# A change to a kernel

A Trainium2 kernel in raw Bass. Each change is traced through the code before it is run; then its result is given, and at the end why.

## The inputs

From the reference program:

~~~python
D_MODEL = 1024
BATCH = 1
SEQ = 1024
DEPTH = 1
SSM_GROUP = 16
SSM_STATE = 64
SSM_WIDTH = D_MODEL // 2
SSM_GROUPS = SSM_WIDTH // SSM_GROUP
HEAD_DIM = 64
ATTN_PATTERNS = ((128, 1), (512, 4), (2048, 16))
N_PATTERNS = len(ATTN_PATTERNS)
HEADS_PER_PATTERN = (D_MODEL // 2) // HEAD_DIM
N_ATTN_HEADS = N_PATTERNS * HEADS_PER_PATTERN
ATTN_WIDTH = N_ATTN_HEADS * HEAD_DIM
ATTN_OUT = HEADS_PER_PATTERN * HEAD_DIM
BLOCK = 128
N_IN = SSM_WIDTH + 3 * ATTN_WIDTH + 2 * D_MODEL
D_FF = 2816
CONV_WIDTH = 3
EPS = 1e-6
kernel_name = "hybrid_s5_dilated_attn_convffn"
_drawn_inputs = setup_inputs
def setup_inputs(seed: int = 0) -> dict:
    key = jax.random.key(seed)
    ks = jax.random.split(key, 24)
    f32 = jnp.float32
    def nrm(k, shape, scale):
        return jax.random.normal(k, shape, f32) * scale
    gp = (DEPTH, SSM_GROUPS, SSM_STATE)
    return {
        'x': nrm(ks[0], (BATCH, SEQ, D_MODEL), 1.0),
        'norm_mix_g': 1.0 + nrm(ks[1], (DEPTH, D_MODEL), 0.02),
        'w_in': nrm(ks[2], (DEPTH, D_MODEL, N_IN), D_MODEL ** -0.5),
        'ssm_lambda_re': -0.5 * jnp.exp(nrm(ks[3], gp, 0.05)),
        'ssm_lambda_im': jnp.broadcast_to(jnp.pi * jnp.arange(SSM_STATE, dtype=f32), gp) + nrm(ks[4], gp, 0.01),
        'ssm_log_dt': jax.random.uniform(ks[5], (DEPTH, SSM_GROUPS), f32, math.log(1e-3), math.log(1e-1)),
        'ssm_b_re': nrm(ks[6], (DEPTH, SSM_GROUPS, SSM_STATE, SSM_GROUP), (2 * SSM_GROUP) ** -0.5),
        'ssm_b_im': nrm(ks[7], (DEPTH, SSM_GROUPS, SSM_STATE, SSM_GROUP), (2 * SSM_GROUP) ** -0.5),
        'ssm_c_re': nrm(ks[8], (DEPTH, SSM_GROUPS, SSM_GROUP, SSM_STATE), SSM_STATE ** -0.5),
        'ssm_c_im': nrm(ks[9], (DEPTH, SSM_GROUPS, SSM_GROUP, SSM_STATE), SSM_STATE ** -0.5),
        'ssm_d': nrm(ks[10], (DEPTH, SSM_WIDTH), 1.0),
        'glu_w_val': nrm(ks[11], (DEPTH, SSM_WIDTH, D_MODEL), SSM_WIDTH ** -0.5),
        'glu_w_gate': nrm(ks[12], (DEPTH, SSM_WIDTH, D_MODEL), SSM_WIDTH ** -0.5),
        'q_norm_g': 1.0 + nrm(ks[13], (DEPTH, HEAD_DIM), 0.02),
        'k_norm_g': 1.0 + nrm(ks[14], (DEPTH, HEAD_DIM), 0.02),
        'w_attn_up': nrm(ks[15], (DEPTH, ATTN_OUT, D_MODEL), ATTN_OUT ** -0.5),
        'w_out': nrm(ks[16], (DEPTH, D_MODEL, D_MODEL), D_MODEL ** -0.5),
        'norm_ffn_g': 1.0 + nrm(ks[17], (DEPTH, D_MODEL), 0.02),
        'ffn_w_gate': nrm(ks[18], (DEPTH, D_MODEL, D_FF), D_MODEL ** -0.5),
        'ffn_w_up': nrm(ks[19], (DEPTH, D_MODEL, D_FF), D_MODEL ** -0.5),
        'ffn_conv_w': nrm(ks[20], (DEPTH, CONV_WIDTH, D_FF), CONV_WIDTH ** -0.5),
        'ffn_conv_b': nrm(ks[21], (DEPTH, D_FF), 0.01),
        'ffn_w_down': nrm(ks[22], (DEPTH, D_FF, D_MODEL), D_FF ** -0.5),
    }
def setup_inputs(seed=0):
    import zlib
    import numpy as np
    out = dict(_drawn_inputs(seed))
    spreads = {}
    factors = {'norm_mix_g': 6.747,
     'ssm_lambda_re': 8.0,
     'ssm_lambda_im': 2.804,
     'ssm_log_dt': 2.904,
     'ssm_b_re': 3.929,
     'ssm_b_im': 3.977,
     'ssm_c_re': 3.93,
     'ssm_c_im': 4.009,
     'q_norm_g': 8.0,
     'k_norm_g': 8.0,
     'norm_ffn_g': 3.701,
     'ffn_conv_b': 8.0}
    for name, (base, spread) in spreads.items():
        noise = np.random.default_rng([zlib.crc32(name.encode()), seed]).standard_normal(out[name].shape)
        drawn = base * np.exp(spread * noise) if base else spread * noise
        out[name] = __import__('jax').numpy.asarray(drawn.astype(out[name].dtype))
    for name, factor in factors.items():
        out[name] = (out[name] * factor).astype(out[name].dtype)
    return out
~~~

## The kernel

This version passes the check below. Parts that the changes do not touch are left out, as marked.

~~~python
from contextlib import ExitStack
import numpy as np
import concourse.bass as bass
from concourse import mybir
F32 = mybir.dt.float32
F32R = mybir.dt.float32r
ALU = mybir.AluOpType
ACT = mybir.ActivationFunctionType
P = 128
T = 1024
D = 1024
KC = D // P
HT = 512
DH = 64
HEADS = 8
HP = HEADS // 2
DIL = (1, 4, 16)
NPAT = len(DIL)
# ... lines 19 to 49 left out
        self.eng, self.sem, self.base, self.n = eng, sem, 0, 0
    def link(self, ins):
        self.n += 1
        ins.then_inc(self.sem, 1)
        self.eng.wait_ge(self.sem, self.base + self.n)
# ... lines 55 to 60 left out
def bass_hybrid_block(nc, xT, wblocks, wup, masks, consts, gmix, gffn, gqk, lam, bmat, cmat, dsk, cw, smallc, out):
    ctx = ExitStack()
    with ctx:
        def sem(name):
            return ctx.enter_context(nc.semaphore(name))
# ... lines 66 to 69 left out
        o_scr = nc.dram_tensor("o_scr", [HP, P, T], F32).ap()
# ... lines 71 to 118 left out
        with ExitStack() as s:
# ... lines 120 to 127 left out
            run_n = sb("run_n", [P, T])
            run_z = sb("run_z", [P, T])
            num = sb("num", [P, T])
            ab_h0 = sb("ab_h0", [P, 2, HT])
            t_num = sb("t_num", [P, 2, HT])
            t_z = sb("t_z", [P, HT])
# ... lines 134 to 136 left out
        with ExitStack() as s:
            sb = tensors(s)
            sb("over_a", [P, 9 * T + T + 2 * T + 4 * T + 4 * HT + HT])
            mask = [sb(f"mask{g}", [P, 2, 256]) for g in range(NPAT)]
# ... lines 141 to 157 left out
            ab = (ab_h0, ab_h1)
# ... lines 159 to 225 left out
            sb("over_t2", [P, 2 * T])
            dhi0 = sb("dhi0", [P, T], F32R)
            dlo0 = sb("dlo0", [P, T], F32R)
            x1r = sb("x1r", [P, KC, T])
            osb = sb("osb", [P, KC // 2, T])
            fhi = sb("fhi", [P, 2, T], F32R)
            flo = sb("flo", [P, 2, T], F32R)
            ff = sb("ff", [P, NF, T])
        dhi, dlo = (dhi0, whi[1]), (dlo0, wlo[1])
        stat = [hx[:], rtmp[:].rearrange("p a g k -> p (a g k)")]
        bank = [ctx.enter_context(nc.psum_tensor(f"bank{i}", [P, HT], F32)) for i in range(8)]
        b_proj, b_nb, b_s, b_t, b_o = bank[0:2], bank[2], bank[3:5], bank[5], bank[6:8]
        loaded = [sem(f"loaded{i}") for i in range(2)]
        hi_done, lo_done = sem("hi_done"), sem("lo_done")
        groups = sem("groups")
        gm_in, gq_in, gqk_done, xadd_done, gpre = (sem(x) for x in ("gm_in", "gq_in", "gqk_done", "xadd_done", "gpre"))
        const_in, cst_in, small_in, lam_in, x_in = sem("const_in"), sem("cst_in"), sem("small_in"), sem("lam_in"), [sem(f"x_in{i}") for i in range(KC)]
        dve_c, act_c, pool_c, waits = sem("dve_c"), sem("act_c"), sem("pool_c"), sem("waits")
        xsq_done, rs_done, ssx_done = sem("xsq_done"), sem("rs_done"), sem("ssx_done")
        prep_a, prep_b = sem("prep_a"), sem("prep_b")
        rot_done, rt_out = sem("rot_done"), sem("rt_out")
        rq_done, rden_done = sem("rq_done"), sem("rden_done")
        pev, sq_done, ss_done, rn_done, nrm_done = (sem(x) for x in ("pev", "sq_done", "ss_done", "rn_done", "nrm_done"))
        vt_done, vev_done = sem("vt_done"), sem("vev_done")
        s_done, smx_done, exp_done, t_done, tev, pv_done = (sem(x) for x in ("s_done", "smx_done", "exp_done", "t_done", "tev", "pv_done"))
# ... lines 251 to 257 stand in the diff
        zb_out = [sem(f"zb_out{i}") for i in range(2)]
        bc_in, tb_done, gt_done, gp_done = sem("bc_in"), sem("tb_done"), sem("gt_done"), sem("gp_done")
        tr_done, w1_done, kt_done, m_in = (sem(x) for x in ("tr_done", "w1_done", "kt_done", "m_in"))
        u_in, rt_in, v_done, state_done, y_done, y_ev, y_out = (
            sem(x) for x in ("u_in", "rt_in", "v_done", "state_done", "y_done", "y_ev", "y_out"))
        mm_zero = sem("mm_zero")
        y_in, ydu, yg_done, ysplit_hi, ysplit = [sem(f"y_in{i}") for i in range(HP)], sem("ydu"), sem("yg_done"), sem("ysplit_hi"), sem("ysplit")
        sga_done, sgt_done, zb_in, z_done = (sem(x) for x in ("sga_done", "sgt_done", "zb_in", "z_done"))
        zs_hi, zs_lo = sem("zs_hi"), sem("zs_lo")
        t2_done, kt_ev, ln_done = sem("t2_done"), sem("kt_ev"), sem("ln_done")
        xr_in = [sem(f"xr_in{i}") for i in range(2)]
        x1_done, x1_out = sem("x1_done"), sem("x1_out")
        hx_done, hhi_done, h_lo = sem("hx_done"), sem("hhi_done"), sem("h_lo")
        cv_done, gelu_done, ff_done = (sem(x) for x in ("cv_done", "gelu_done", "ff_done"))
        gs_done, tap_done = sem("gs_done"), sem("tap_done")
        tsc_done, tadd_done, thi_done, tlo_done = (sem(x) for x in ("tsc_done", "tadd_done", "thi_done", "tlo_done"))
        t_in = [sem(f"t_in{i}") for i in range(2)]
        pair_in = [sem(f"pair_in{i}") for i in range(2)]
        hi_p, lo_p, prod = sem("hi_p"), sem("lo_p"), sem("prod")
        copied, cdone, s_added = sem("copied"), sem("cdone"), sem("s_added")
        ff_out, ff_in = [sem(f"ff_out{i}") for i in range(2)], [sem(f"ff_in{i}") for i in range(2)]
        acc_done = sem("acc_done")
        fs_lo, down_used, tile_done = sem("fs_lo"), sem("down_used"), sem("tile_done")
        x1r_in, out_ready, out_done = sem("x1r_in"), sem("out_ready"), sem("out_done")
        def fbank(p, w, h):
            return bank[4 * (1 - p) + 2 * w + h][:]
# ... lines 284 to 302 left out
        def natural(ap, g, h):
            dil = DIL[g]
            v = ap.rearrange("p (i r) -> p r i", r=dil)
            return half(ap, h).rearrange("p (r i) -> p r i", r=1) if dil == 1 else v[:, h * dil // 2:(h + 1) * dil // 2, :]
        def split2(ap, g):
            dil = DIL[g]
            return ap.rearrange("p (r i) -> p r i", r=1 if dil == 1 else dil // 2)
# ... lines 310 to 325 left out
        def _(sp_):
# ... lines 327 to 337 left out
            for g in range(NPAT):
# ... lines 339 to 373 left out
            sp_.wait_ge(pool_dma, 16 * HP)
            for q in range(HP - 1):
                if q == 2:
                    sp_.wait_ge(osplit, 1)
                sp_.dma_start(o_st[:, q % 2, :], o_scr[q]).then_inc(o_in[q], 16)
            load(B_E1 + 3, wup[1], 1, HT)
            sp_.wait_ge(o_ready, 2 * HP)
# ... lines 381 to 505 left out
        def _(pool):
            chain = Chain(pool, pool_c)
            def lo(n, par, cols=1024):
                pool.wait_ge(hi_done, n + 1)
                pool.tensor_tensor(wlo[par][:, 0:cols], raw[par][:, 0:cols], whi[par][:, 0:cols].bitcast(F32),
                                   ALU.subtract).then_inc(lo_done, 1)
            link, tt = chain.link, pool.tensor_tensor
            def cmul(dr, di, ar, ai, br, bi, tmp):
                link(tt(dr, ar, br, ALU.mult))
                link(tt(tmp, ai, bi, ALU.mult))
                link(tt(dr, dr, tmp, ALU.subtract))
                link(tt(di, ai, br, ALU.mult))
                link(tt(tmp, ar, bi, ALU.mult))
                link(tt(di, di, tmp, ALU.add))
            def ssm_powers():
                pool.wait_ge(prep_a, 2)
                link(tt(pr[:, 8], pr[:, 7], pr[:, 7], ALU.mult))
                link(pool.tensor_scalar(er[:, 1], pr[:, 8], -2.0, 1.0, ALU.mult, ALU.add))
# ... lines 524 to 535 left out
            def ssm_ratio():
                lr, li = lam_s[:, 0], lam_s[:, 1]
                pool.wait_ge(rden_done, 1)
                link(pool.tensor_scalar(pr[:, 9], er[:, 1], -1.0, None, ALU.add))
                link(tt(pr[:, 10], pr[:, 9], lr, ALU.mult))
                link(tt(pr[:, 11], ei[:, 1], li, ALU.mult))
                link(tt(pr[:, 10], pr[:, 10], pr[:, 11], ALU.add))
# ... lines 543 to 545 left out
                link(tt(pr[:, 11], pr[:, 11], pr[:, 9], ALU.subtract))
# ... lines 547 to 557 left out
            def seeds(hp):
                pool.wait_ge(prep_b, 2)
                pool.wait_ge(rt_out, 32 * hp + 1)
                chain.link(pool.tensor_copy(rt0[:, :, :, 1], seed[:, bass.ds(RSTEP * hp, RB)]))
# ... lines 562 to 573 left out
            def tb_table(it):
# ... lines 575 to 578 left out
                chain.link(pool.tensor_tensor(tb[:], cr, b0, ALU.mult))
                chain.link(pool.tensor_tensor(ttmp[:, :, 0:CH], ci, b1, ALU.mult))
                chain.link(pool.tensor_tensor(tb[:], tb[:], ttmp[:, :, 0:CH], ALU.add))
                pool.sem_inc(tb_done, 1)
            def c_table(it, dst, x, y, lo_, n, done):
# ... lines 584 to 586 left out
                chain.link(pool.tensor_tensor(dst[:], cr, c0, ALU.mult))
                chain.link(pool.tensor_tensor(ttmp[:, :, 0:n], ci, c1, ALU.mult))
                chain.link(pool.tensor_tensor(dst[:], dst[:], ttmp[:, :, 0:n], ALU.add))
                pool.sem_inc(done, 1)
            def g_table(it):
                c_table(it, gg, g_a, g_b, 0, CH + 1, gt_done)
            def gp_table(it):
                c_table(it, gp, g_c, g_d, 1, CH, gp_done)
            def qk_scale(n, g, b, gi):
                pool.wait_ge(rn_done, 4 * n + gi + 1)
                pool.wait_ge(pev, 2 * (b + gi // 2) + gi % 2 + 1)
                dst = by_residue((qn if gi < 2 else kn)[g][:, :], g, gi % 2)
                src = rn[:, gi % 2, :].rearrange("p (i r) -> p i r", r=DIL[g])
                pool.tensor_tensor(dst, dst, src, ALU.mult).then_inc(nrm_done, 1)
            def first():
                pool.memset(rt0[:, :, 0, 0], 1.0)
                pool.memset(rt0[:, :, 1, 0], 0.0)
                pool.sem_inc(rt_out, 1)
                pool.dma_start(cws[:], cw).then_inc(pool_dma, 16)
                pool.memset(er[:, 0], 1.0)
                pool.memset(ei[:, 0], 0.0)
                lo(0, 0)
                lo(1, 1)
                ssm_powers()
                ssm_ratio()
                lo(2, 0)
                ssm_tables()
# ... lines 614 to 619 stand in the diff
                    if n is not None and j % 4 == 0:
                        k = j // 4 + 1
# ... lines 622 to 638 stand in the diff
                    if n is None and j == 0:
                        lo(B_E1, 0)
                        pool.wait_ge(prep_b, 2)
                        tb_table(0)
                    if n is None and j == 4:
# ... lines 644 to 652 stand in the diff
            stage_a(pool, first, slot, ublock)
            def e1(it, last=False):
                b = B_E1 + 4 * it
                lo(b + 1, 1, HT)
                lo(b + 2, 0)
                if not last:
                    pool.wait_ge(kt_done, it + 1)
                    tb_table(it + 1)
                lo(b + 3, 1, HT)
                lo(b + 4, 0)
                if not last:
                    pool.wait_ge(y_done, 2 * it + 2)
                    g_table(it + 1)
                    gp_table(it + 1)
            lo(B_E1 + 2, 0, HT)
            lo(B_E1 + 3, 1, HT)
            pool.wait_ge(kt_done, 1)
            tb_table(1)
            lo(B_E1 + 4, 0)
            pool.wait_ge(y_done, 2)
            g_table(1)
            gp_table(1)
            with pool.Fori(1, 3) as it:
                chain.enter(it - 1, 9)
                e1(it)
            chain.leave(2)
            e1(3, last=True)
            pool.sem_inc(z_done, 2)
            with pool.Fori(0, KC) as m:
                chain.enter(m, 2)
# ... lines 683 to 685 left out
                for h in range(2):
                    pool.wait_ge(sga_done, 2 * m + h + 1)
                    pool.wait_ge(t2_done, 2 * m + h + 3)
                    chain.link(pool.tensor_tensor(t2[:, h, :], t2[:, h, :], sg2[:, h, :], ALU.mult))
                    pool.tensor_tensor(half(zt[:, m, :], h), t2[:, h, :], half(zb2[:], h), ALU.add).then_inc(z_done, 1)
            chain.leave(KC)
            def add_squares(k, p):
                pool.wait_ge(xsq_done, KC + 2 * k + 2)
                pool.wait_ge(acc_done, k)
                pool.tensor_tensor(ssq[:], ssq[:], sqb1[:, p, :], ALU.add).then_inc(acc_done, 1)
# ... lines 696 to 706 left out
            def rest(i, u, u_par):
                pool.wait_ge(hi_p, SLOTS * u + i)
                pool.tensor_tensor(piece[i][1], weights(u_par)[i], piece[i][0].bitcast(F32), ALU.subtract).then_inc(lo_p, 1)
# ... lines 710 to 717 left out
            def lo_down(n, par):
                pool.wait_ge(hi_done, n + 1)
                pool.tensor_tensor(dlo[par][:], raw[par][:], dhi[par][:].bitcast(F32), ALU.subtract).then_inc(lo_done, 1)
# ... lines 721 to 724 left out
        def _(pe):
            def mm3(ps, par, w0, k_list, hi, lo_, h, start, stop):
                for k in k_list:
                    c = w0(k)
                    a, b, x, y = whi[par][:, c:c + P], wlo[par][:, c:c + P], half(hi[:, k, :], h), half(lo_[:, k, :], h)
                    nc.tensor.matmul(ps, a, x, start=start and k == k_list[0], stop=False)
                    nc.tensor.matmul(ps, a, y, start=False, stop=False)
                    last = nc.tensor.matmul(ps, b, x, start=False, stop=stop and k == k_list[-1])
# ... lines 733 to 737 left out
            def sum_squares(n, gi):
                pe.wait_ge(sq_done, 4 * n + gi + 1)
                nc.tensor.matmul(b_nb[:], blk_ones, sq[:, gi % 2, :], start=True, stop=True).then_inc(ss_done, 1)
            def first():
# ... lines 742 to 744 left out
                for k in range(KC + LAG):
# ... lines 746 to 761 left out
                    if k == KC - 1:
                        pe.wait_ge(xadd_done, KC - 1)
                        for h, bk in enumerate((b_t, b_nb)):
# ... lines 765 to 789 left out
            def slot(n, g, b, a, ag, hp):
                par0 = {0: 0, 1: 1, 2: 0}.get(g)
                for j in range(12):
                    if n is None and j < 4:
                        quarter(B_U3, 1, j)
                    if n is None and j in GB0_STEPS:
                        quarter(B_E1, 0, GB0_STEPS.index(j))
                    if n is not None:
# ... lines 798 to 806 left out
                    if a is not None:
                        if j in (0, 1):
                            if j == 0:
                                pe.wait_ge(m_read, 2 * a + 1)
# ... lines 811 to 814 left out
                            for c in range(4):
                                last = nc.tensor.transpose(b_nb[:, c * P:(c + 1) * P], vt[:, (4 * j + c) * P:(4 * j + c + 1) * P], ident)
                            last.then_inc(vt_done, 1)
                    if n is not None and j in (2, 4, 6, 8):
# ... lines 819 to 824 left out
                    if a is not None and j in (9, 11):
                        h = (j - 9) // 2
                        pe.wait_ge(stat_done, 2 * a + h + 1)
                        if h:
                            pe.wait_ge(m_read, 2 * a + 2)
                        elif n is not None:
                            pe.wait_ge(ln_done, 4 * n + 4)
                        for s_ in range(4):
                            last = nc.tensor.transpose(b_nb[:, s_ * P:(s_ + 1) * P], stat[h][:, s_ * P:(s_ + 1) * P], ident)
                        last.then_inc(mt_done, 1)
                    if a is not None and j in (10, 11):
                        h = j - 10
                        if h:
                            pe.wait_ge(d_read, 2 * a + 2)
# ... lines 839 to 843 left out
                    if a is not None:
# ... lines 845 to 870 left out
                        if 2 <= j < 10:
                            s_ = j - 2
                            pe.wait_ge(exp_done, 8 * a + s_ + 1)
                            if s_ == 0:
                                pe.wait_ge(d_read, 2 * a + 1)
# ... lines 876 to 912 left out
            def chunk_outputs(it):
# ... lines 914 to 916 left out
                for sub in range(2):
                    for q4 in range(4):
                        gl = 4 * sub + q4
                        ps = bank[4 + sub][:, q4 * P:(q4 + 1) * P]
                        nc.tensor.matmul(ps, mm_[:, gl], uu[:, gl], start=True, stop=False)
                        nc.tensor.matmul(ps, gg[:, gl, 1:].rearrange("p n c -> p (n c)"), ww[:, gl], start=False, stop=False)
                        last = nc.tensor.matmul(ps, gp[:, gl].rearrange("p n c -> p (n c)"), wt[:, gl], start=False, stop=True)
# ... lines 924 to 930 left out
            def up(m, par, h):
                pe.wait_ge(zb_done, 2 * m + h + 1)
                mm3(bank[2 + h][:], par, cols, range(HP), ohi, olo, h, True, True).then_inc(groups, 1)
            def e1(it):
                for p in range(2):
# ... lines 936 to 950 left out
                    up(m, 1, 0)
                    up(m, 1, 1)
# ... lines 953 to 956 left out
            pe.wait_ge(d_read, 2 * 12 + 1)
# ... lines 958 to 963 left out
            for p in range(2):
                ready(B_E1 + 2 + p)
                up(p, p, 0)
                if p == 0:
                    pe.wait_ge(gpre, 2 * 1 + 1)
                up(p, p, 1)
# ... lines 970 to 1013 left out
            def ffn_chunk(ps, w, h, k):
                a, b, x, y = ffn_mm(w, h, k)
                nc.tensor.matmul(ps, a, x, start=k == 0, stop=False)
                nc.tensor.matmul(ps, a, y, start=False, stop=False)
                last = nc.tensor.matmul(ps, b, x, start=False, stop=k == KC - 1)
# ... lines 1019 to 1085 left out
            def down(idx, par, start=False, stop=False, free=None):
                ready(B_D + idx)
                for c in range(2):
                    pe.wait_ge(fs_lo, 2 * idx + c + 1)
                    for m in range(4):
                        for h in range(2):
# ... lines 1092 to 1099 left out
                            x, y, ps = half(fhi[:, c, :], h), half(flo[:, c, :], h), dbank(m, h)[:]
                            nc.tensor.matmul(ps, dhi[par][:, r], x, start=start and c == 0, stop=False)
                            nc.tensor.matmul(ps, dhi[par][:, r], y, start=False, stop=False)
                            last = nc.tensor.matmul(ps, dlo[par][:, r], x, start=False, stop=stop and c == 1)
# ... lines 1104 to 1106 left out
            for mh in range(2):
                i0 = 11 * mh
                down(i0, mh, start=True, free=mh)
                with pe.Fori(0, 4) as j:
                    for q in range(2):
                        down(i0 + 1 + 2 * j + q, (mh + 1 + q) % 2)
                down(i0 + 9, (mh + 1) % 2)
                down(i0 + 10, mh, stop=True)
        @block.scalar
        def _(act):
# ... lines 1117 to 1119 left out
            chain = Chain(act, act_c)
# ... lines 1121 to 1140 left out
            def rms(rs, banks, n):
                for h in range(2):
                    act.wait_ge(ssx_done, n + h + 1)
                    chain.link(act.activation(half(rs[:], h), banks[h][:], ACT.Ln, scale=1.0 / D, bias=epsc))
# ... lines 1145 to 1151 left out
            def rnorm(n, gi, free):
# ... lines 1153 to 1155 left out
                act.activation(rn[:, gi % 2, :], b_nb[:], ACT.Ln, scale=1.0 / DH, bias=epsc).then_inc(ln_done, 1)
# ... lines 1157 to 1163 left out
            def first():
# ... lines 1165 to 1168 left out
                rms(rs0, (b_t, b_nb), 0)
# ... lines 1170 to 1175 left out
                pass
            def reciprocal_z(hp, ag, h):
                nz = natural(run_z[:, :], ag, h)
                act.wait_ge(z_sum, 2 * hp + h + 1)
                chain.link(act.activation(nz, nz, ACT.Ln))
                act.activation(nz, nz, ACT.Exp, scale=-1.0).then_inc(rz_done, 1)
            def slot(n, g, b, a, ag, hp):
                for j in range(12):
                    if n is not None and j % 2 and j < 8:
                        square(n, g, b, j // 2)
                    if a is not None and 2 <= j < 10:
                        s_ = j - 2
                        act.wait_ge(t_done, 8 * a + s_ + 1)
                        src, dst = (x.rearrange("p (h q) -> p h q", h=2)[:, :, keys(ag, s_):] for x in (b_t[:], ptr[:, s_ % 2, :]))
                        act.activation(dst, src, ACT.Copy).then_inc(tev, 1)
                    if n is not None and j in (2, 4, 6, 8):
                        rnorm(n, (j - 2) // 2, True)
                    if a is not None and j in (0, 2, 4, 6):
                        act.wait_ge(smx_done, 4 * a + j // 2 + 1)
                        for s_ in (j, j + 1):
                            s0 = keys(ag, s_)
                            for x in range(2):
                                last = act.activation(sp[:, s_ % 4, x, s0:], sp[:, s_ % 4, x, s0:], ACT.Exp,
                                                      bias=negm[:, s_, x:x + 1], accum_out=den[:, s_, x:x + 1])
                            last.then_inc(exp_done, 1)
                    if a is not None and j == 8 and hp < HP - 1:
# ... lines 1202 to 1211 stand in the diff
                act.activation(half(zb[p][:], h), half(zb[p][:], h), ACT.Sigmoid).then_inc(sg_done, 1)
            def e1(it, first=False, last=False):
                if first:
                    act.wait_ge(u_out, 16 * HP + 1)
                else:
                    act.wait_ge(y_out, 16 * CH * it)
                for sub in range(2):
                    act.wait_ge(tr_done, 2 * it + sub + 1)
                    v = bank[4 + sub][:].rearrange("p (g s) -> p g s", s=P)
                    r = slice(4 * sub, 4 * sub + 4)
                    act.activation(w1[:, r], v, ACT.Copy)
                    act.activation(w1p[:, r, 0:NST], v[:, :, NST:], ACT.Copy)
                    act.activation(w1p[:, r, NST:], v[:, :, 0:NST], ACT.Copy, scale=-1.0).then_inc(w1_done, 1)
                if not first:
                    sigmoid_b(it, 0, 0)
                act.wait_ge(kt_done, it + 1)
                act.activation(kt[:, 0:4], bank[6][0:GC, :].rearrange("p (g s) -> p g s", s=P), ACT.Copy)
                act.activation(kt[:, 4:8], bank[7][0:GC, :].rearrange("p (g s) -> p g s", s=P), ACT.Copy).then_inc(kt_ev, 1)
                if first:
                    for h in range(2):
                        sigmoid_b(0, 1, h)
                else:
                    sigmoid_b(it, 0, 1)
                act.wait_ge(kt_ev, it + 1)
                if first:
                    act.wait_ge(mm_zero, 1)
# ... lines 1238 to 1257 left out
            reciprocal_z(HP - 1, NPAT - 1, 1)
# ... lines 1259 to 1387 left out
        def _(dve):
            V = nc.vector
            chain = Chain(dve, dve_c)
            link = chain.link
            TT = V.tensor_tensor
            def hi(n, par, cols=1024, need=None):
                dve.wait_ge(loaded[par], 16 * ring_use(n, par))
                if need is not None:
                    dve.wait_ge(groups, need)
                V.tensor_copy(whi[par][:, 0:cols], raw[par][:, 0:cols]).then_inc(hi_done, 1)
# ... lines 1398 to 1401 left out
            dve.sem_inc(m_read, 1)
            dve.sem_inc(d_read, 1)
# ... lines 1404 to 1418 left out
            link(V.tensor_scalar(pr[:, 3], pr[:, 2], 1.0 / two_pi, big, ALU.mult, ALU.add))
            link(V.tensor_scalar(pr[:, 3], pr[:, 3], -big, None, ALU.add))
            link(V.scalar_tensor_tensor(pr[:, 4], pr[:, 3], -c1, pr[:, 2], ALU.mult, ALU.add))
            link(V.scalar_tensor_tensor(pr[:, 4], pr[:, 3], -c2, pr[:, 4], ALU.mult, ALU.add))
            link(V.tensor_scalar(pr[:, 4], pr[:, 4], 3.1415925, -3.1415925, ALU.min, ALU.max))
            V.tensor_scalar(pr[:, 5], pr[:, 4], 0.5, None, ALU.mult).then_inc(prep_b, 1)
            link(TT(pr[:, 2], lr, lr, ALU.mult))
            link(TT(pr[:, 3], li, li, ALU.mult))
            link(TT(pr[:, 2], pr[:, 2], pr[:, 3], ALU.add))
            V.reciprocal(pr[:, 3], pr[:, 2]).then_inc(rden_done, 1)
            dve.wait_ge(gq_in, 16)
            V.tensor_scalar(gq[:, 0:1], gq[:, 0:1], gq[:, 1:2], DH ** -0.5, ALU.mult, ALU.mult).then_inc(gqk_done, 1)
            hi(0, 0)
            dve.wait_ge(gm_in, 16)
            for k in range(KC):
                dve.wait_ge(hhi_done, k + 1)
                V.scalar_tensor_tensor(hlo[:, k, :], x0[:, k, :], gm[:, k:k + 1], hhi[:, k, :].bitcast(F32),
                                       ALU.mult, ALU.subtract).then_inc(h_lo, 1)
                if k == 0:
                    hi(1, 1)
                    continue
                dve.wait_ge(xsq_done, k + 1)
                if k > 1:
                    dve.wait_ge(xadd_done, k - 1)
                acc = utmp[:].rearrange("p j k -> p (j k)")
                TT(acc, acc, (sq, rn)[k % 2][:].rearrange("p a t -> p (a t)"), ALU.add).then_inc(xadd_done, 1)
            hi(2, 0, need=2)
            def evict_u(hp, n, h):
                dve.wait_ge(groups, 2 * n + h + 1)
                if h == 0:
                    dve.wait_ge(u_out, 16 * hp + 1)
                TT(utmp[:].rearrange("p j k -> p k j")[:, h * NCH // 2:(h + 1) * NCH // 2, :],
# ... lines 1451 to 1484 stand in the diff
                if ag == NPAT - 1:
                    dve.sem_inc(z_sum, 1)
            def gate_in(it, p, h, bk=None):
                dve.wait_ge(groups, 2 * (B_E1 + (4 * it + 2 * p if not isinstance(it, int) or it else p)) + h + 1)
                if not isinstance(it, int) or it:
                    dve.wait_ge(zb_out[p], 16 * it)
                TT(half(zb[p][:], h), (bk or bank[h])[:], half(rs0[:], h), ALU.mult).then_inc(gpre, 1)
            def evict(g, b, gi, ps):
                dve.wait_ge(groups, 2 * (b + gi // 2) + gi % 2 + 1)
                dst = (qn[g], kn[g], vt)[gi // 2]
                src, rs = (x.rearrange("p (i r) -> p i r", r=DIL[g]) for x in (ps[:], half(rs0[:], gi % 2)))
                TT(by_residue(dst[:, :], g, gi % 2), src, rs, ALU.mult).then_inc(pev, 1)
            def first():
                dve.wait_ge(rs_done, 2)
                evict(0, 0, 0, b_proj[0])
                evict(0, 0, 1, b_proj[1])
                hi(3, 1, need=4)
                evict(0, 0, 2, b_s[0])
                evict(0, 0, 3, b_s[1])
                evict(0, 0, 4, b_o[0])
                evict(0, 0, 5, b_o[1])
                dve.wait_ge(prep_b, 2)
                dve.wait_ge(const_in, 16 * 2)
            def slot(n, g, b, a, ag, hp):
                par0 = {0: 0, 1: 1, 2: 0}.get(g)
                for j in range(12):
                    if n is not None and j % 4 == 0:
                        k = j // 4
                        hi(b + k + 1, (par0 + k + 1) % 2, need=2 * (b + k))
                    if a is not None and j < 2:
                        dve.wait_ge(vt_done, 2 * a + j + 1)
                        V.tensor_copy(vv[ag][:, 4 * j:4 * j + 4, :].rearrange("p c d -> p (c d)"), b_nb[:]).then_inc(vev_done, 1)
                    if a is not None and j in (0, 2, 4, 6):
                        if j == 0:
                            dve.wait_ge(mask_in[ag], 16 * (hp + 1))
                        dve.wait_ge(s_done, 4 * a + j // 2 + 1)
                        dve.sem_inc(waits, 1)
                        dve.wait_ge(h_lo, KC)
                        for s_ in (j, j + 1):
                            s0 = keys(ag, s_)
                            for x in range(2):
                                last = V.tensor_tensor_reduce(out=sp[:, s_ % 4, x, s0:], in0=b_s[x][:, 256 * (s_ % 2) + s0:256 * (s_ % 2) + 256],
                                                              in1=mask[ag][:, x, s0:], scale=1.0, scalar=-3e38, op0=ALU.add, op1=ALU.max,
# ... lines 1528 to 1535 stand in the diff
                        evict_u(hp, B_U3, j // 2 - 1)
                    if n is None and j == 4:
                        hi(B_E1 + 1, 1, need=2 * B_E1)
                    if a is not None and j in (8, 9):
                        h = j - 8
                        dve.wait_ge(exp_done, 8 * a + 4 * h + 4)
                        for i, x in enumerate((negm, den)):
                            last = V.tensor_copy(half(stat[h], i).rearrange("p (s h d) -> p s h d", h=2, d=DH),
                                                 x[:, 4 * h:4 * h + 4, :].unsqueeze(3).broadcast_to([P, 4, 2, DH]))
                        last.then_inc(stat_done, 1)
                    if g == 2 and j == 11 and hp < HP - 1:
                        hi(b + 4, 0, need=2 * (b + 3))
                    if n is None and j >= 10:
# ... lines 1549 to 1555 stand in the diff
                        link(V.tensor_copy(ohi[:, q, :], o_st[:, q % 2, :]))
                        TT(olo[:, q, :], o_st[:, q % 2, :], ohi[:, q, :].bitcast(F32), ALU.subtract).then_inc(osplit, 1)
                    hi(B_E1 + 2, 0, HT, need=2 * (B_E1 + 1))
            stage_a(dve, first, slot, ublock)
            dve.wait_ge(o_ready, 2 * HP)
            link(V.tensor_copy(ohi[:, HP - 1, :], num[:]))
            TT(olo[:, HP - 1, :], num[:], ohi[:, HP - 1, :].bitcast(F32), ALU.subtract).then_inc(osplit, 1)
            dve.wait_ge(osplit, HP)
            V.memset(mm_[:], 0.0).then_inc(mm_zero, 1)
            link(V.memset(zz[:, :, 0], 0.0))
            def gated(it, p, block):
                for h in range(2):
                    m = 2 * it + p
                    dve.wait_ge(sg_done, 2 * m + h + 3)
                    dve.wait_ge(groups, 2 * block + h + 1)
                    TT(half(zb[p][:], h), bank[2 + h][:], half(zb[p][:], h), ALU.mult).then_inc(zb_done, 1)
            def rotate(it):
                dve.wait_ge(rt_in, 32 * (it + 1))
                for sub in range(2):
                    dve.wait_ge(v_done, 2 * it + sub + 1)
                    r = slice(4 * sub, 4 * sub + 4)
                    v0, v1 = (bank[4 + 2 * sub + i][:].rearrange("p (g k) -> p g k", k=NCH) for i in range(2))
                    TT(ww[:, r], v0, rt[:, r, 0, 1:], ALU.mult)
                    link(TT(wt[:, r], v1, rt[:, r, 1, 1:], ALU.mult))
                    link(TT(ww[:, r], ww[:, r], wt[:, r], ALU.add))
            def scan(it):
                for gl in range(GB):
                    d = mag8[:].rearrange("p (b g) -> p b g", g=GB)[:, it][:, gl:gl + 1]
                    last = V.tensor_tensor_scan(zz[:, gl, 1:], d.broadcast_to([P, NCH - 1]), ww[:, gl, 0:NCH - 1], 0.0, ALU.mult, ALU.add)
# ... lines 1585 to 1587 left out
            def y_du(q):
                dve.wait_ge(y_in[q], 32)
                V.scalar_tensor_tensor(yraw[:, q, :], uraw[:, q, :], dsk_s[:, q:q + 1], yraw[:, q, :], ALU.mult, ALU.add).then_inc(ydu, 1)
            def y_lo(q):
                dve.wait_ge(ysplit_hi, q + 1)
                TT(ylo[:, q, :], gt[:, q % 2, :], yhi[:, q, :].bitcast(F32), ALU.subtract).then_inc(ysplit, 1)
# ... lines 1594 to 1618 left out
            with dve.Fori(1, 3) as it:
                chain.enter(it - 1, 5)
                e1(it)
            chain.leave(2)
# ... lines 1623 to 1629 left out
            def z_lo(k):
                dve.wait_ge(zs_hi, k + 1)
                TT(hlo[:, k, :], zt[:, k, :], hhi[:, k, :].bitcast(F32), ALU.subtract).then_inc(zs_lo, 1)
# ... lines 1633 to 1654 left out
            for m in range(KC):
# ... lines 1656 to 1663 left out
                for h in range(2):
                    dve.wait_ge(groups, G_F + 2 * m + h + 1)
                    TT(half(x1[:, m % XR, :], h), bank[2 * (m % 2) + h][:], half(xin[:, m % 2, :], h), ALU.add).then_inc(x1_done, 1)
# ... lines 1667 to 1669 left out
                V.scalar_tensor_tensor(quarter_of(m, 1), x1[:, m % XR, :].rearrange("p (h t) -> p h t", h=2), gf[:, m:m + 1],
                                       quarter_of(m, 0).bitcast(F32), ALU.mult, ALU.subtract).then_inc(h_lo, 1)
            link(V.memset(gbuf[:, :, 0:2], 0.0))
            def t_adds(c):
                dve.wait_ge(tsc_done, c + 1)
                b11, b12, b21, b22 = (tbuf[c % 2][:, i, h * HT:(h + 1) * HT] for i in range(2) for h in range(2))
                link(TT(b22, b22, b12, ALU.subtract))
                link(TT(b12, b12, b11, ALU.subtract))
                link(TT(b11, b11, b22, ALU.add))
                TT(b21, b21, b11, ALU.subtract).then_inc(tadd_done, 1)
            def t_lo(c):
                dve.wait_ge(thi_done, c + 1)
                for i in range(2):
                    last = TT(tlo[:, 2 * i:2 * i + 2, c, :], tbuf[c % 2][:, i, :].rearrange("p (h t) -> p h t", h=2),
                              thi[:, 2 * i:2 * i + 2, c, :].bitcast(F32), ALU.subtract)
                last.then_inc(tlo_done, 1)
            def s_adds(i2, p, first=False):
# ... lines 1687 to 1693 left out
                TT(st[:, S_1], w["A21"], w[I_A22], ALU.add).then_inc(s_added, 1)
                TT(st[:, S_3], w[I_A11], w["A21"], ALU.subtract).then_inc(s_added, 1)
                dve.wait_ge(s_added, 4 * u + 1)
                TT(st[:, S_2], st[:, S_1], w[I_A11], ALU.subtract).then_inc(s_added, 1)
                dve.wait_ge(s_added, 4 * u + 3)
                TT(st[:, S_4], w[I_A12], st[:, S_2], ALU.subtract).then_inc(s_added, 1)
            def conv(f2, p):
                w = conv_w(f2, p)
                dve.wait_ge(tap_done, 2 * f2 + p + 1)
                link(V.scalar_tensor_tensor(cv[:], gbuf[:, p, 1:T + 1], w[:, 1:2], cv[:], ALU.mult, ALU.add))
                V.scalar_tensor_tensor(cv[:], gbuf[:, p, 0:T], w[:, 0:1], cv[:], ALU.mult, ALU.add).then_inc(cv_done, 1)
# ... lines 1705 to 1720 left out
            def finish_unit(i2, p):
# ... lines 1722 to 1724 left out
                TT(up_t[:, 0], up_t[:, 0], pbank(I_A22), ALU.add).then_inc(cdone, 1)
# ... lines 1726 to 1728 left out
            def unit(i2, p, first=False, last=False):
# ... lines 1730 to 1740 left out
                TT(g[0], s1_t[:], pbank(I_A12), ALU.add).then_inc(cdone, 1)
# ... lines 1742 to 1744 left out
                TT(up_t[:, 0], s1_t[:], pbank(I_S2), ALU.add).then_inc(cdone, 1)
# ... lines 1746 to 1753 left out
                TT(g[1], up_t[:, 0], up_t[:, 1], ALU.add).then_inc(cdone, 1)
# ... lines 1755 to 1758 left out
                TT(g[1], g[1], pbank(I_S4), ALU.add).then_inc(cdone, 1)
# ... lines 1760 to 1763 left out
                TT(up_t[:, 0], up_t[:, 0], pbank(I_S3), ALU.add).then_inc(cdone, 1)
                dve.wait_ge(cdone, SLOTS * u + N_U3)
                TT(up_t[:, 1], up_t[:, 0], up_t[:, 1], ALU.add).then_inc(cdone, 1)
            def hi_down(n, par):
                dve.wait_ge(loaded[par], 16 * ring_use(n, par))
                V.tensor_copy(dhi[par][:], raw[par][:]).then_inc(hi_done, 1)
            def fsplit(idx, j2, c, first=False):
# ... lines 1771 to 1773 left out
                link(V.tensor_copy(fhi[:, c, :], src))
                TT(flo[:, c, :], src, fhi[:, c, :].bitcast(F32), ALU.subtract).then_inc(fs_lo, 1)
            def down(idx, j2, par, arrived):
# ... lines 1777 to 1800 left out
            with dve.Fori(1, NU // 2 - 1) as i2:
                chain.enter(i2 - 1, 6)
                for p in range(2):
                    unit(i2, p)
            chain.leave(NU // 2 - 2)
# ... lines 1806 to 1808 left out
            for mh in range(2):
                i0 = 11 * mh
                with dve.Fori(0, 5) as j:
                    chain.enter(j, 4)
                    for q in range(2):
                        down(i0 + 2 * j + q, 2 * j + q + 1, (mh + q + 1) % 2, ((q + 1) % 2, 32 * (j + q + 1)))
                chain.leave(5)
# ... lines 1816 to 1820 left out
                for m in range(4):
# ... lines 1822 to 1825 left out
                    for h in range(2):
                        if mh:
                            dve.wait_ge(out_done, 64)
                        TT(half(osb[:, m, :], h), dbank(m, h)[:], half(x1r[:, 4 * mh + m, :], h), ALU.add).then_inc(out_ready, 1)
                if mh == 0:
                    fsplit(11, 0, 1)
def bias_tables():
    i = np.arange(1, NPAT * HEADS + 1, dtype=np.float32)
    slopes = np.exp2(-8.0 * i / (NPAT * HEADS)).astype(np.float32).reshape(HEADS, NPAT).T
    q, k = np.arange(P)[:, None], np.arange(2 * P)[None, :]
    delta = q + P - k
    out = np.empty((NPAT, HEADS, P, 2 * P), np.float32)
# ... lines 1838 to 1844 left out
    return np.ascontiguousarray(out.reshape(NPAT, HP, 2, P, 2 * P).transpose(0, 1, 3, 2, 4))
# ... lines 1846 to 1848 left out
def kernel(**inputs):
# ... lines 1850 to 1853 left out
    aw = NPAT * HEADS * DH
    u_b = blocks(w_in[:, :SSM_W])
    qkv = blocks(w_in[:, SSM_W:SSM_W + 3 * aw]).reshape(3, NPAT, HP, P, D)
# ... lines 1857 to 1862 left out
    for hp in range(HP - 1):
# ... lines 1864 to 1910 left out
~~~

## The check

Each version is built for the chip and then run in the instruction-level simulator with its race detector on. The run must end, and the outputs must be finite and agree with the reference within bounds. A version can fail by a data race, a semaphore race, a deadlock, NaN or inf, wrong values, a read of memory that it has not written, or a refusal by the build. The simulator fills memory that was never written with NaN and refuses most reads of bytes that still belong to an earlier tile. The race detector takes semaphore waits and drains, with what follows from them, as order. Queue order serves between TensorE's matmuls and transposes, except in the row-tile case below; on another engine it does not order a compute instruction's write after an earlier compute instruction's read, whatever the distance. It also counts as data races, when nothing orders them, two engines on one PSUM bank and 32-partition quadrant, reads included; two matmuls from different row tiles of one tiling mode into one bank and quadrant; and two Pool instructions in which different Q7 cores both read or both write the same 16 partitions, the cores being counted from each operand's start partition. A wait on an engine's compute instruction covers its earlier compute instructions. Most reads of SBUF or PSUM bytes last written under another tensor's name are refused, padding included.

## Change 1, to the kernel above

~~~diff
--- before.py
+++ after.py
@@ -251,7 +251,7 @@
         mask_in = [sem(f"mask_in{g}") for g in range(NPAT)]
         mt_done, dt_done, m_read, d_read, ab_exp, merged, stat_done = (
             sem(x) for x in ("mt_done", "dt_done", "m_read", "d_read", "ab_exp", "merged", "stat_done"))
-        z_sum, rz_done = sem("z_sum"), sem("rz_done")
+        z_sum, rz_done, ab_in = sem("z_sum"), sem("rz_done"), sem("ab_in")
         o_ready, pool_dma, u_out = sem("o_ready"), sem("pool_dma"), sem("u_out")
         o_in, osplit = [sem(f"o_in{i}") for i in range(HP - 1)], sem("osplit")
         sg_done, zb_done = sem("sg_done"), sem("zb_done")
@@ -614,6 +614,19 @@
                 lo(3, 1)
                 for gi in range(4):
                     qk_scale(0, 0, 0, gi)
+            def rescale(ag, hp, h):
+                nm = natural(num[:, :], ag, h)
+                pool.wait_ge(ab_exp, hpc(hp, ag) + h + 1)
+                chain.link(pool.tensor_tensor(nm, nm, split2(ab[h][:, 0, :], ag), ALU.mult))
+            def weigh(a, ag, hp, h):
+                nm = natural(num[:, :], ag, h)
+                pool.wait_ge(d_read, 2 * a + h + 2)
+                pool.tensor_tensor(nm, nm, split2(t_num[:, h, :], ag), ALU.add).then_inc(merged, 1)
+            def normalise(ag, hp, h):
+                nm = natural(num[:, :], ag, h)
+                pool.wait_ge(merged, hpc(hp, ag) + h + 3)
+                pool.wait_ge(rz_done, 2 * hp + h + 1)
+                pool.tensor_tensor(nm, nm, natural(run_z[:, :], ag, h), ALU.mult).then_inc(o_ready, 1)
             def slot(n, g, b, a, ag, hp):
                 par0 = {0: 0, 1: 1, 2: 0}.get(g)
                 for j in range(12):
@@ -622,17 +635,20 @@
                         lo(b + k, (par0 + k) % 2)
                     if n is not None and j in (3, 5, 7, 9):
                         qk_scale(n, g, b, (j - 3) // 2)
+                    if a and ag == 0 and j == 0:
+                        weigh(a - 1, 2, hp - 1, 1)
+                        normalise(2, hp - 1, 1)
+                        pool.wait_ge(o_ready, 2 * hp)
+                        pool.dma_start(o_scr[hp - 1], num[:]).then_inc(pool_dma, 16)
                     if a is not None and ag > 0 and j in (10, 11):
                         h = j - 10
-                        nm = natural(num[:, :], ag, h)
-                        pool.wait_ge(ab_exp, hpc(hp, ag) + h + 1)
-                        chain.link(pool.tensor_tensor(nm, nm, split2(ab[h][:, 0, :], ag), ALU.mult))
-                        pool.wait_ge(d_read, 2 * a + h + 2)
-                        pool.tensor_tensor(nm, nm, split2(t_num[:, h, :], ag), ALU.add).then_inc(merged, 1)
-                        if ag == NPAT - 1:
-                            pool.wait_ge(merged, hpc(hp, ag) + h + 3)
-                            pool.wait_ge(rz_done, 2 * hp + h + 1)
-                            pool.tensor_tensor(nm, nm, natural(run_z[:, :], ag, h), ALU.mult).then_inc(o_ready, 1)
+                        rescale(ag, hp, h)
+                        if ag == 1 or n is None or h == 0:
+                            weigh(a, ag, hp, h)
+                        if ag == 2 and n is None:
+                            normalise(ag, hp, h)
+                        elif ag == 2 and h:
+                            normalise(ag, hp, 0)
                     if ag == 0 and j == 11 and hp < HP - 1:
                         seeds(hp)
                         rotations(1, 16)
@@ -644,9 +660,6 @@
                         lo(B_E1 + 1, 1)
                         g_table(0)
                         gp_table(0)
-                if n is not None and ag == NPAT - 1:
-                    pool.wait_ge(o_ready, 2 * hp + 2)
-                    pool.dma_start(o_scr[hp], num[:]).then_inc(pool_dma, 16)
             def hpc(hp, ag):
                 return 4 * hp + 2 * (ag - 1)
             pool.sem_inc(merged, 2)
@@ -1202,10 +1215,12 @@
                         act.dma_start(mask[ag][:], masks[ag, hp + 1]).then_inc(mask_in[ag], 16)
                     if a is not None and ag and j >= 10:
                         h = j - 10
-                        act.wait_ge(m_read, 2 * a + h + 2)
+                        act.wait_ge(ab_in, 4 * hp + 2 * (ag - 1) + h + 1)
                         act.activation(ab[h][:], ab[h][:], ACT.Exp).then_inc(ab_exp, 1)
-                        if ag == NPAT - 1 and (n is not None or h == 0):
-                            reciprocal_z(hp, ag, h)
+                        if ag == NPAT - 1 and h:
+                            reciprocal_z(hp, ag, 0)
+                    if a and ag == 0 and j == 1:
+                        reciprocal_z(hp - 1, NPAT - 1, 1)
             stage_a(act, first, slot, ublock)
             def sigmoid_b(it, p, h):
                 act.wait_ge(gpre, 4 * it + 2 * p + h + 1)
@@ -1451,34 +1466,41 @@
                    b_proj[h][:].rearrange("p (k j) -> p k j", j=CH), half(rs0[:], h).rearrange("p (k j) -> p k j", j=CH),
                    ALU.mult).then_inc(pev, 1)
             def ublock(hp, n):
-                for h in range(2):
-                    evict_u(hp, n, h)
+                a = 3 * hp + 1
+                merge_psum(a, 1, hp, 1)
+                evict_u(hp, n, 0)
+                merge_z(a, 1, hp, 1)
+                evict_u(hp, n, 1)
             def merge_max(a, ag, hp, h):
                 dve.wait_ge(mt_done, 2 * a + h + 1)
-                nn, ps, new = natural(run_n[:, :], ag, h), split2(b_nb[:], ag), split2(t_z[:], ag)
+                nn, ps = natural(run_n[:, :], ag, h), split2(b_nb[:], ag)
                 if ag == 0:
-                    if h == 0:
-                        dve.wait_ge(pool_dma, 16 * (hp + 1))
                     V.tensor_copy(nn, ps).then_inc(m_read, 1)
                     return
+                down, up = (split2(ab[h][:, i, :], ag) for i in range(2))
                 dve.wait_ge(merged, 4 * hp + 2 * (ag - 1) + h + 1)
                 dve.wait_ge(m_read, 2 * a + h + 1)
-                link(TT(new, ps, nn, ALU.min))
-                TT(split2(ab[h][:, 0, :], ag), new, nn, ALU.subtract)
-                TT(split2(ab[h][:, 1, :], ag), new, ps, ALU.subtract).then_inc(m_read, 1)
-                dve.wait_ge(m_read, 2 * a + h + 2)
-                link(V.tensor_copy(nn, new))
-            def merge_sums(a, ag, hp, h):
+                link(TT(up, nn, ps, ALU.subtract))
+                TT(nn, nn, ps, ALU.min).then_inc(m_read, 1)
+                link(V.tensor_scalar(down, up, -1.0, 0.0, ALU.mult, ALU.min))
+                V.tensor_scalar(up, up, 0.0, None, ALU.min).then_inc(ab_in, 1)
+            def merge_psum(a, ag, hp, h):
                 nm, nz = natural(num[:, :], ag, h), natural(run_z[:, :], ag, h)
                 dve.wait_ge(pv_done, 8 * a + 4 * h + 4)
                 dve.wait_ge(dt_done, 2 * a + h + 1)
                 if ag == 0:
+                    if h == 0:
+                        dve.wait_ge(pool_dma, 16 * (hp + 1))
                     V.tensor_copy(nm, split2(b_o[h][:], ag))
                     V.tensor_copy(nz, split2(b_t[:], ag)).then_inc(d_read, 1)
                     return
                 dve.wait_ge(ab_exp, 4 * hp + 2 * (ag - 1) + h + 1)
                 TT(t_num[:, h, :], b_o[h][:], ab[h][:, 1, :], ALU.mult)
                 TT(t_z[:], b_t[:], ab[h][:, 1, :], ALU.mult).then_inc(d_read, 1)
+            def merge_z(a, ag, hp, h):
+                if ag == 0:
+                    return
+                nz = natural(run_z[:, :], ag, h)
                 link(TT(nz, nz, split2(ab[h][:, 0, :], ag), ALU.mult))
                 dve.wait_ge(d_read, 2 * a + h + 2)
                 link(TT(nz, nz, split2(t_z[:], ag), ALU.add))
@@ -1528,8 +1550,14 @@
                                                               accum_out=mx[:, s_ % 2, x:x + 1])
                         link(last)
                         V.tensor_scalar(negm[:, j:j + 2, :], mx[:], -1.0, None, ALU.mult).then_inc(smx_done, 1)
+                    if a and ag < 2 and j == 0:
+                        merge_psum(a - 1, (ag + 2) % 3, hp - (ag == 0), 1)
+                    if a is not None and j == 11:
+                        merge_psum(a, ag, hp, 0)
                     if n is not None and j % 2:
                         evict(g, b, j // 2, b_proj[j // 2 % 2])
+                    if a and ag < 2 and j == 1:
+                        merge_z(a - 1, (ag + 2) % 3, hp - (ag == 0), 1)
                     if n is None and j == 0:
                         hi(B_E1, 0, need=2 * B_U3)
                     if n is None and j in (2, 4):
@@ -1549,7 +1577,11 @@
                         gate_in(0, 0, j - 10)
                     if a is not None and j >= 10:
                         merge_max(a, ag, hp, j - 10)
-                        merge_sums(a, ag, hp, j - 10)
+                    if a is not None and j == 11:
+                        merge_z(a, ag, hp, 0)
+                        if n is None:
+                            merge_psum(a, ag, hp, 1)
+                            merge_z(a, ag, hp, 1)
                 if n is None:
                     for q in range(HP - 1):
                         dve.wait_ge(o_in[q], 16)
~~~

### Trace

1. Hunks in order.
- Semaphores: `ab_in` is added.
- Pool helpers: `rescale`, `weigh` and `normalise` now hold the `num` merge, with `ab_exp`, `d_read`, `merged`, `rz_done` and `o_ready`.
- Pool slot: `weigh`/`normalise` of pattern 2, half 1, and the `o_scr` DMA move to j == 0 of the next ag == 0 slot. The tail DMA is removed.
- ACT slot: the exp waits on `ab_in`. `reciprocal_z` for half 0 moves to j == 11, and for half 1 to j == 1 of the next ag == 0 slot.
- DVE `ublock`: merges unit 3*hp+1, half 1, around the two evictions.
- DVE `merge_max`: writes up and down straight into `ab`. The old `merge_sums` is split into `merge_psum` (b_o, b_t, `d_read`) and `merge_z` (run_z).
- DVE slot: half 0 is merged at j == 11. Half 1 is deferred to j == 0/1 of the next slot if `ag < 2`, or merged in place if `n is None`.

2. `ab` arithmetic. run_n holds the negated max. The new min is min(nn, ps). With up = nn-ps, `down` is min(-(nn-ps), 0) = min(ps-nn, 0), which equals new-nn. `up` becomes min(nn-ps, 0), which equals new-ps. Both match the old values. `link(TT(up, nn, ps, ...))` finishes before nn is overwritten, and `link` on `down` finishes before `up` is rewritten in place. The last op carries `ab_in`, so it covers `down` as well.

3. `ab_in` counts. ACT waits for 4*hp + 2*(ag-1) + h + 1. DVE increments it once for each half with ag > 0, so hp=0, ag=1, h=0 gives 1 and hp=3, ag=2, h=1 gives 12+2+2 = 16. The counts agree. `m_read` is still incremented once per half, now on the min, after both reads of b_nb; the first read is linked and the second carries the increment. A PE transpose into b_nb after `m_read` is therefore ordered.

4. Is `ab[h]` overwritten while still in use? `merge_max` waits `merged` >= 4*hp+2*(ag-1)+h+1. With the initial 2, hp=1, ag=1, h=0 asks for 5, which is 2 (initial) + 2 (pattern 1) + 1 (pattern 2, half 0 of hp 0), so the Pool reader of ab[0] has finished. DVE's own reader of `ab[h][:, 0]` in `merge_z` is linked. That closes it.

5. Pool/ACT/DVE handshake in a pattern 2 slot. DVE j=10 does `merge_max(0)`. At j=11 it does `merge_psum(0)`, `merge_max(1)`, `merge_z(0)`. `merge_psum(0)` needs `ab_exp` for half 0, which ACT issues at j=10. ACT at j=11 waits for `ab_in` of half 1, then reaches `reciprocal_z(hp, 2, 0)`, which waits z_sum 2*hp+1; `merge_z(0)` supplies it. Pool h=0 does rescale and weigh. At hp=3 it also normalises, and the `rz_done` it waits for comes from ACT after DVE's `z_sum` and needs nothing later on Pool. There is no cycle here.

6. `num` reuse. In slot a=3, hp=1, Pool j=0 does weigh(2, 2, 0, 1), which waits d_read >= 4+1+2 = 7. DVE gives 1 initial + 2*3 = 7 once j=0's merge_psum(2, 2, 0, 1) has run. normalise waits merged >= 0+2+1+3 = 6 = 2+4. It also waits rz_done 2, which ACT supplies at j == 1 after DVE `merge_z` at j == 1. The DMA follows `o_ready` 2. At j=11 DVE waits pool_dma 16*2, which is cws plus this DMA, before overwriting `num`. run_z of half 1 is likewise read before that DMA. Closed.

7. Who merges each half 1? Tabulated by slot:
- ag=0, unit a=3hp: deferred, done in the slot of a+1 (ag=1, `ag < 2` true), with arguments (a, 0, hp).
- ag=2, hp<3: done in slot 3(hp+1), ag=0, with arguments (a-1, 2, hp-1).
- ag=1: the next slot has ag=2, so `if a and ag < 2` is false; only `ublock(hp, n)` can do it.
- a=11: in place, since n is None.

So every pattern 1 half 1 rests on a `ublock` call, the last of them for unit 10, hp=3.

8. Is DVE's `ublock` called for hp=3? `stage_a` is left out. The printed lines show where the u block of hp=3 goes. PE has `if n is None and j < 4: quarter(B_U3, 1, j)`, and DVE has `if n is None and j in (2, 4)` with `evict_u(hp, B_U3, j // 2 - 1)`. Both sit inside slot a=11. Blocks run 0..8 for q/k/v of one hp and 9 for u, and `hi(b + 4, 0, need=2 * (b + 3))` at g == 2 is limited to `hp < HP - 1`, the heads with a separate u block before the next hp. For hp=3, block B_E1 is instead prepared in slot a=11 by `hi(B_E1, 0, need=2 * B_U3)`. A `ublock(3, ...)` as well would compute and evict u a second time and raise `pev` twice more. So the printed lines indicate `ublock` for hp 0, 1, 2 only.

9. Following unit 10 with that. In slot a=10 (n=11, not None), DVE j=11 runs `merge_psum(10, 1, 3, 0)`, giving d_read = 1 + 20 + 1 = 22. Half 1 is not done, since n is not None. Slot a=11 has ag=2, so its j == 0 and j == 1 branches skip. No other printed line merges (10, 1).

10. Consequences. Pool in slot a=10, j=11 calls `weigh(a, ag, hp, h)` because ag == 1, and waits d_read >= 2*10+1+2 = 23. It stops there at 22. PE in slot a=11, at j=2 with s_=0, waits `d_read, 2 * a + 1` = 23 before the PV step, so it stops too. DVE can raise d_read to 23 only in `merge_psum(11, 2, 3, 0)` at j=11, and that first waits `pv_done, 8 * a + 4 * h + 4` = 92. Those PV results need PE beyond its wait. DVE also waits `merged` >= 4*3+2+0+1 = 15 in `merge_max(11, 2, 3, 0)`; 2 + 12 + 1 = 15 is met by (3, 1, 0), so that wait does not stop it. The cycle is PE on d_read 23 and DVE on pv_done, with Pool held behind the same count. PE's quarters of B_E1 also need `lo(B_E1, 0)`, which comes later on the stopped Pool queue.

11. Remaining place: t_z. `merge_psum` of half 1 rewrites t_z after `merge_z(0)`, whose read is linked. b_t and b_o of half 1 are held until d_read by PE's `2 * a + 1` wait. No earlier fault shows in slots 0 to 10.

12. Weighing. The arithmetic, the `ab_in` counts and the reuse of `num` all close. The missing half-1 merge of unit 10 is met on every schedule, provided the left-out `stage_a` does not call `ublock` for hp=3, which the U3 lines inside slot 11 speak against. The expected result is that the run stops in the last attention slot, with PE and Pool waiting for d_read 23.

Verdict before the run: it deadlocks (chance of passing: 6 in 100).

### Result

The version deadlocked.

~~~text
DeadlockException: Deadlock detected!
simulate(): machine quiescent with 47 timeline(s) still parked — deadlock:
  core 0 I-10692: parked on SemWait { wait: SyncWait { sync_type: semaphore, id: 142, ant_name: Some("s_done"), wait_mode: sem_ge_imm, wait_value: Some(47), wait_reg: None }, receive_overhead_ns: 11 }
  core 0 I-1372: parked on SemWait { wait: SyncWait { sync_type: semaphore, id: 154, ant_name: Some("d_read"), wait_mode: sem_ge_imm, wait_value: Some(23), wait_reg: None }, receive_overhead_ns: 35 }
  core 0 I-167: parked on SemWait { wait: SyncWait { sync_type: semaphore, id: 135, ant_name: Some("pev"), wait_mode: sem_ge_imm, wait_value: Some(80), wait_reg: None }, receive_overhead_ns: 0 }
  core 0 I-5384: parked on SemWait { wait: SyncWait { sync_type: semaphore, id: 154, ant_name: Some("d_read"), wait_mode: sem_ge_imm, wait_value: Some(23), wait_reg: None }, receive_overhead_ns: 29 }
[cut]
~~~

## Trying a fix

Steps 7 to 10 found it: `d_read` 23 is the wait of PE and Pool, left at 22. `s_done` 47 is 4*11+2+1, DVE at j == 4, past any `ublock`. Unit 10's half 1 needs its merge in slot 11, at j == 0/1 as for other deferred halves.

~~~diff
--- before.py
+++ after.py
@@ -1551,5 +1551,5 @@
                         link(last)
                         V.tensor_scalar(negm[:, j:j + 2, :], mx[:], -1.0, None, ALU.mult).then_inc(smx_done, 1)
-                    if a and ag < 2 and j == 0:
+                    if a and (ag < 2 or n is None) and j == 0:
                         merge_psum(a - 1, (ag + 2) % 3, hp - (ag == 0), 1)
                     if a is not None and j == 11:
@@ -1557,5 +1557,5 @@
                     if n is not None and j % 2:
                         evict(g, b, j // 2, b_proj[j // 2 % 2])
-                    if a and ag < 2 and j == 1:
+                    if a and (ag < 2 or n is None) and j == 1:
                         merge_z(a - 1, (ag + 2) % 3, hp - (ag == 0), 1)
                     if n is None and j == 0:
~~~

In slot 11 the arguments become (10, 1, 3, 1), so `d_read` reaches 23 at j == 0, before PE's wait at j == 2, and DVE demonstrably gets past j == 0. `ab_exp` 14 comes from slot 10, and no half is merged twice. The last `merged`, `rz_done` and `o_ready` counts recount correctly. What remains is a race or a later fault that the deadlock hid, likely in the left-out lines, so passing is favoured but not certain. Chance of passing: 80 in 100.

The patched version passed the check.

The pass confirms that unit 10's half-1 merge was missing and that slot 11 can hold it; the patched version was not run on a chip. The patch cures the fault by issuing the merge, with half 1 still deferred across slots and no part of the change given up. The two conditions were tested only together. "Past any `ublock`" guesses at the left-out `stage_a`, and the first run's counts support it.

## Why change 1 failed

The rule comes from the code: a wait whose count no reachable increment supplies never ends. Before the change, `merge_sums` ran for both halves of every unit inside that unit's own slot, so slot 11 began with unit 10 fully merged, whatever block stood between the slots. A chip would hang too; the Trainium skill's page "Debugging Trainium Hangs" lists unsatisfiable waits as a cause (not run).

The trace in hindsight. Steps 7 to 9 decided it, with 22 against 23 counted correctly. Step 10 is false in "The cycle is PE on d_read 23 and DVE on pv_done": the message has `s_done` 47, so DVE stops at j=4 of slot 11, before the `pv_done` 92 wait at j=11. Step 8 rested on the left-out `stage_a`, inferred from the U3 lines. The message supports it: a wait for `pev` 80 is parked. Twelve units of six `evict` calls (unit 0 in `first`, the others in slots) and eight u evictions give 72 + 8 = 80, and the last of these comes after the `s_done` 47 wait at j=4 of slot 11, so it was not reached. With an extra `ublock(3, ...)` the count would already have stood at 81. The patched version's pass agrees with this reading.

To carry over. When a merge is deferred from one pipeline slot to the next, tabulate which call performs it for every unit, the last slots included where a separate block is folded into the slot. Then compare the resulting semaphore count with each wait.
